# A change to a kernel

A Trainium2 kernel in Tile. Each change is traced through the code before it is run; then its result is given, and at the end why.

## The inputs

From the reference program:

~~~python
D_MODEL = 1024
BATCH = 1
SEQ = 2048
DEPTH = 1
GRID_W = 64
MIX_WIDTH = 2 * D_MODEL
HG_WIDTH = MIX_WIDTH // 2
HG_HEAD_DIM = 128
HG_HEADS = HG_WIDTH // HG_HEAD_DIM
HG_CHUNK = 32
NA_WIDTH = MIX_WIDTH - HG_WIDTH
NA_HEAD_DIM = 64
NA_HEADS = NA_WIDTH // NA_HEAD_DIM
NA_ROWS_MAX = 8
NA_KC = 16
NA_SPAN = 2 * NA_KC
IN_COLS = 5 * HG_WIDTH + 4 * NA_WIDTH
ADA_COLS = 3 * D_MODEL
DEEPNORM_ALPHA = (2 * DEPTH) ** 0.25
DEEPNORM_BETA = (8 * DEPTH) ** -0.25
LN_EPS = 1e-5
RMS_EPS = 1e-6
kernel_name = "hymba_hgrn2_natten_deepnorm_encoder"
_drawn_inputs = setup_inputs
def setup_inputs(seed: int = 0) -> dict:
    key = jax.random.key(seed)
    ks = jax.random.split(key, 12)
    f32 = jnp.float32
    x = jax.random.normal(ks[0], (BATCH, SEQ, D_MODEL), f32)
    c = jax.random.normal(ks[1], (BATCH, D_MODEL), f32)
    ada_w = jax.random.normal(ks[2], (DEPTH, D_MODEL, ADA_COLS), f32) * D_MODEL ** -0.5
    ada_b = jax.random.normal(ks[3], (DEPTH, ADA_COLS), f32) * 0.02
    w_in = jax.random.normal(ks[4], (DEPTH, D_MODEL, IN_COLS), f32) * D_MODEL ** -0.5
    lb_logits = jax.random.normal(ks[5], (2, DEPTH, HG_WIDTH), f32)
    hg_norm_g = 1.0 + 0.02 * jax.random.normal(ks[6], (DEPTH, HG_HEAD_DIM), f32)
    rpb = jax.random.normal(ks[7], (DEPTH, NA_HEADS, 2 * NA_ROWS_MAX - 1, 2 * NA_KC - 1), f32) * 0.1
    w_out = jax.random.normal(ks[8], (DEPTH, MIX_WIDTH, D_MODEL), f32) * (MIX_WIDTH ** -0.5 * DEEPNORM_BETA)
    ln_g = 1.0 + 0.02 * jax.random.normal(ks[9], (DEPTH, D_MODEL), f32)
    ln_b = 0.02 * jax.random.normal(ks[10], (DEPTH, D_MODEL), f32)
    return {"x": x, "c": c, "ada_w": ada_w, "ada_b": ada_b, "w_in": w_in, "lb_logits": lb_logits,
            "hg_norm_g": hg_norm_g, "rpb": rpb, "w_out": w_out, "ln_g": ln_g, "ln_b": ln_b}
def setup_inputs(seed=0):
    import zlib
    import numpy as np
    out = dict(_drawn_inputs(seed))
    spreads = {}
    factors = {'ada_b': 4.584, 'hg_norm_g': 68.912, 'rpb': 62.222, 'ln_g': 22.032, 'ln_b': 23.242}
    for name, (base, spread) in spreads.items():
        noise = np.random.default_rng([zlib.crc32(name.encode()), seed]).standard_normal(out[name].shape)
        drawn = base * np.exp(spread * noise) if base else spread * noise
        out[name] = __import__('jax').numpy.asarray(drawn.astype(out[name].dtype))
    for name, factor in factors.items():
        out[name] = (out[name] * factor).astype(out[name].dtype)
    return out
~~~

## The kernel

This version passes the check below.

~~~python
import math
from contextlib import ExitStack, contextmanager
import concourse.bass as bass
import concourse.tile as tile
from concourse import mybir
from concourse.masks import make_identity
from concourse._compat import with_exitstack
F32 = mybir.dt.float32
F32R = mybir.dt.float32r
U32 = mybir.dt.uint32
AF = mybir.ActivationFunctionType
ALU = mybir.AluOpType
PSUM = bass.MemoryType.PSUM
D = 1024
SEQ = 2048
P = 128
KT = D // P
HALF = 1024
GRP = 512
NHEAD = 8
NPAIR = 8
GW = 64
BIG = -1.0e30
ECAP = 1.0e18
ALPHA = 2.0 ** 0.25
LN_EPS = 1e-5
PRI = 1500
RMS_EPS = 1e-6
KS = (0, 8, 24, 32)
@with_exitstack
def body(ctx: ExitStack, tc: tile.TileContext, t):
    nc = tc.nc
    dve, act, pool, pe = nc.vector, nc.scalar, nc.gpsimd, nc.tensor
    dma = nc.sync.dma_start
    x, out = t["x"], t["out"]
    cp = ctx.enter_context(tc.tile_pool(name="cp", bufs=1))
    pp = ctx.enter_context(tc.tile_pool(name="pp", bufs=2, space=PSUM))
    main = ctx.enter_context(ExitStack())
    hp = main.enter_context(tc.tile_pool(name="hp", bufs=1))
    wp = main.enter_context(tc.tile_pool(name="wp", bufs=2))
    sh = main.enter_context(tc.tile_pool(name="sh", bufs=2))
    cur = {}
    @contextmanager
    def psum_phase(name, psb, pmap={}):
        with tc.tile_pool(name="p" + name, bufs=1, space=PSUM, reuse_waits="tile") as q:
            cur.update(psum=q, ps=psb, map=pmap)
            yield
    @contextmanager
    def phase(name, bufs, smap={}):
        with tc.tile_pool(name=name, bufs=1, reuse_waits="tile") as p:
            cur.update(pool=p, bufs=bufs, smap=smap, lo=pool if name[0] == "h" else dve)
            yield
    def dram(name, shape, dt=F32):
        if name in t:
            return t[name]
        return nc.dram_tensor(name, shape, dt, kind="Internal").ap()
    yq = [dram(f"yq{i}", (P, 4, SEQ)) for i in range(4)]
    yT = [yq[i // 4][:, i % 4, :] for i in range(16)]
    gate_d = dram("gate_d", (8, P))
    hs = [dram(f"hs{k}", (P, 2, HALF)) for k in range(KT)]
    op_d = [dram(f"op{i}", (P, HALF)) for i in range(NHEAD)]
    qb_d = [dram(f"qb{i}", (P, HALF)) for i in range(NHEAD)]
    sg_d = [dram(f"sgd{i}", (P, HALF)) for i in range(NHEAD)]
    nq_d = [dram(f"nq{i}", (P, 512)) for i in range(NPAIR)]
    nk_d = [dram(f"nk{i}", (P, 768)) for i in range(NPAIR)]
    nv_d = [dram(f"nv{i}", (P, 768)) for i in range(NPAIR)]
    ng_d = [dram(f"ng{i}", (P, 512)) for i in range(NPAIR)]
    tedge = dram("tedge", (NPAIR, 3, 16, 15, 2, 32))
    tint = dram("tint", (NPAIR, 3, 16, 22, 2, 32))
    cnt = [0]
    def nm(s):
        cnt[0] += 1
        return f"{s}_{cnt[0]}"
    def tl(tag, dt=F32, shape=None):
        if tag in cur["smap"]:
            tag = cur["smap"][tag]
            return sh.tile([P, 512], dt, tag=tag, name=nm(tag), bufs=SH[tag])
        return cur["pool"].tile([P, 512] if shape is None else shape, dt, tag=tag, name=nm(tag), bufs=cur["bufs"].get(tag, 1))
    def short(dt=F32):
        return tl("s", dt)
    def ps(tag="mx"):
        if tag == "pj":
            return pp.tile([P, 512], F32, tag=tag, name=nm("pj"))
        tag = cur["map"].get(tag, tag)
        return cur["psum"].tile([P, 512], F32, tag=tag, name=nm("ps"), bufs=cur["ps"][tag])
    act.preload_act_table_set("natural_log_exp_and_others")
    ident = cp.tile([P, P], F32, name="ident")
    make_identity(nc, ident)
    ones = cp.tile([P, P], F32R, name="ones")
    pool.memset(ones.bitcast(F32), 1.0)
    eps_ln = cp.tile([P, 1], F32, name="eps_ln")
    pool.memset(eps_ln, LN_EPS)
    eps_rms = cp.tile([P, 1], F32, name="eps_rms")
    pool.memset(eps_rms, RMS_EPS)
    adab = cp.tile([P, 24], F32, name="adab")
    dma(adab, t["ada_b"])
    shift = cp.tile([P, KT], F32, name="shift")
    scale1 = cp.tile([P, KT], F32, name="scale1")
    gatec = cp.tile([P, KT], F32, name="gatec")
    mod = {}
    def mod_init():
        c = mod["c"] = tl("cb", shape=[P, D])
        dma(c, t["c"].to_broadcast([P, D]))
        r = tl("ada", shape=[P, D])
        act.activation(r, c, AF.Exp, scale=-1.0)
        sigmoid(r)
        dve.tensor_mul(c, c, r)
    def modcol(j, dst, plus):
        w = tl("ada", shape=[P, D])
        dma(w, t["ada_w"][j])
        s = cp.tile([P, 1], F32, tag="mods", name=nm("mods"), bufs=4)
        if plus and j < 8 + MODP:
            pool.tensor_tensor(w, w, mod["c"], op=ALU.mult)
            act.activation(w, w, AF.Copy, accum_out=s)
        else:
            dve.tensor_tensor_reduce(w, w, mod["c"], scale=1.0, scalar=0.0, op0=ALU.mult, op1=ALU.add, accum_out=s)
        dve.scalar_tensor_tensor(dst, s, plus, adab[:, j:j + 1], op0=ALU.add, op1=ALU.add)
    def modgate():
        for m in range(8):
            modcol(16 + m, gatec[:, m:m + 1], 0.0)
        dma(gate_d.rearrange("m p -> p m"), gatec)
    def rstd_of(dst, var, epst, scale, newton=True):
        n = dst.shape[1]
        v = cp.tile([P, n], F32, tag="rs_v", name=nm("v"), bufs=4)
        dve.tensor_scalar(v, var, scale, epst, op0=ALU.mult, op1=ALU.add)
        l = cp.tile([P, n], F32, tag="rs_l", name=nm("l"), bufs=4)
        act.activation(l, v, AF.Ln)
        act.activation(dst, l, AF.Exp, scale=-0.5)
        dve.tensor_mul(l, dst, dst)
        dve.tensor_mul(l, l, v)
        dve.tensor_scalar(l, l, -0.5, 1.5, op0=ALU.mult, op1=ALU.add)
        dve.tensor_mul(dst, dst, l)
    def ln_tile(src, dst, on_act=0):
        st = cp.tile([P, 2, 6], F32, tag="bnst", name=nm("bnst"), bufs=4)
        for i in range(2):
            dve.bn_stats(st[:, i, :], src[i])
        mv = cp.tile([P, 2], F32, tag="bnmv", name=nm("bnmv"), bufs=4)
        dve.bn_aggr(mv, st)
        r = cp.tile([P, 1], F32, tag="bnr", name=nm("bnr"), bufs=4)
        rstd_of(r, mv[:, 1:2], LN_EPS, 1.0)
        if on_act:
            b = cp.tile([P, 1], F32, tag="bnr", name=nm("bnr"), bufs=4)
            dve.scalar_tensor_tensor(b, mv[:, 0:1], -1.0, r, op0=ALU.mult, op1=ALU.mult)
        for i in range(2):
            if i < on_act:
                act.activation(dst[i], src[i], AF.Identity, scale=r, bias=b)
            else:
                dve.tensor_scalar(dst[i], src[i], mv[:, 0:1], r, op0=ALU.subtract, op1=ALU.mult)
    def xhat_tiles(g):
        xs = []
        for i in range(4):
            xt = [tl("x"), tl("x")]
            r0 = g * GRP + i * P
            for a in range(2):
                dma(xt[a], x[r0:r0 + P, a * 512:(a + 1) * 512])
            ln_tile(xt, xt, ONACT)
            xs.append(xt)
        return xs
    def h_piece(xs, k, hi, lo, e_lo):
        pt = ps("pt")
        for i in range(4):
            pe.transpose(pt[:, i * P:(i + 1) * P], xs[i][k // 4][:, (k % 4) * P:(k % 4 + 1) * P], ident)
        tmp = short()
        act.activation(tmp, pt, AF.Identity, scale=scale1[:, k:k + 1], bias=shift[:, k:k + 1])
        dve.tensor_copy(hi, tmp)
        e_lo.tensor_tensor(lo, tmp, hi, op=ALU.subtract)
    hts = {}
    RL = 1
    ONACT = 2
    MODP = 4
    def h_alloc():
        for g in range(2):
            for k in range(KT):
                for s in range(2):
                    hts[g, k, s] = hp.tile([P, GRP], F32R, tag=f"h{g}_{k}_{s}", name=nm("h"))
    def load_split(src, nb, alloc=None, pri=PRI):
        his, los = [], []
        with tc.high_priority(offset=pri):
            for i in range(nb):
                raw = wp.tile([P, 512], F32, tag="wraw", name=nm("wr"))
                dma(raw, src(i))
                if alloc:
                    hi, lo = alloc("wh"), alloc("wl")
                else:
                    hi = wp.tile([P, 512], F32R, tag="whi", name=nm("wh"), bufs=3)
                    lo = wp.tile([P, 512], F32R, tag="wlo", name=nm("wl"), bufs=3)
                act.activation(hi, raw, AF.Copy)
                (cur["lo"] if not alloc or i else pool).tensor_tensor(lo, raw, hi, op=ALU.subtract)
                his.append(hi)
                los.append(lo)
        return his, los
    def proj_mm(pz, his, los, g, k):
        wh = his[k // 4][:, (k % 4) * P:(k % 4 + 1) * P]
        wl = los[k // 4][:, (k % 4) * P:(k % 4 + 1) * P]
        for n, (a, b) in enumerate(((wh, hts[g, k, 0]), (wh, hts[g, k, 1]), (wl, hts[g, k, 0]))):
            pe.matmul(pz, a, b, start=(k == 0 and n == 0), stop=(k == KT - 1 and n == 2))
    def proj(ct):
        wv = t["w_in"][ct]
        his, los = load_split(lambda i: wv[:, i * 512:(i + 1) * 512], 2)
        for g in range(2):
            pz = ps("pj")
            for k in range(KT):
                proj_mm(pz, his, los, g, k)
            yield pz
    lbt = cp.tile([P, 16], F32, name="lbt")
    l1m = cp.tile([P, 16], F32, name="l1m")
    def lower_bounds():
        lg = cp.tile([P, 16], F32, name="lbl")
        dma(lg, t["lb_logits"])
        dve.tensor_tensor(lbt, lg, lg, op=ALU.subtract)
        act.activation(lbt, lbt, AF.Exp)
        dve.reciprocal(lg, lbt)
        dve.tensor_mul(lbt, lbt, lg)
        dve.tensor_tensor(lbt, lbt, lbt, op=ALU.subtract)
        dve.tensor_scalar(l1m, lbt, -1.0, 1.0, op0=ALU.mult, op1=ALU.add)
        act.activation(l1m, l1m, AF.Ln)
    normg = cp.tile([P, 1], F32, name="normg")
    dma(normg, t["hg_norm_g"])
    sfb, pdb, pd_i, msk = [], [], [0], {}
    def hgrn_init():
        p = cur["pool"]
        for n, shape in (("mska", [P, P]), ("mskd", [P, 2, 32]), ("msks", [P, 32])):
            msk[n] = p.tile(shape, F32, tag=n, name=n)
            dma(msk[n], t[n])
        for i in range(2):
            b = p.tile([P, 2 * P], F32, tag=f"pdb{i}", name=f"pdb{i}")
            pool.memset(b, 0.0)
            pdb.append(b)
        for u in range(NHEAD):
            sfb.append(p.tile([P, P], F32, tag=f"sfb{u}", name=f"sfb{u}"))
    def sigmoid(e):
        dve.tensor_scalar_min(e, e, ECAP)
        act.activation(e, e, AF.Ln, bias=1.0)
        act.activation(e, e, AF.Exp, scale=-1.0)
    def rms_out(u, g, o_sb, sg, tok):
        sq = tl("t")
        act.activation(sq, o_sb, AF.Square)
        pss = ps("ss")
        sh_ = tl("rh", F32R)
        dve.tensor_copy(sh_, sq)
        pe.matmul(pss, ones, sh_, start=True, stop=False)
        sl_ = tl("rl", F32R)
        (pool if RL else dve).tensor_tensor(sl_, sq, sh_, op=ALU.subtract)
        pe.matmul(pss, ones, sl_, start=False, stop=True)
        r = tl("t")
        act.activation(r, pss, AF.Ln, scale=1.0 / 128.0, bias=eps_rms)
        act.activation(r, r, AF.Exp, scale=-0.5)
        dve.tensor_mul(r, r, o_sb)
        yv = tl("t")
        pool.tensor_tensor(yv, r, sg, op=ALU.mult)
        dma(yT[u][:, tok:tok + 512], yv)
    def v4(tl, b):
        return tl.rearrange("p (n c) -> p n c", c=b)
    def hgrn_proj(u, half):
        st = {"e": {}, "q": [], "vt": [], "sg": []}
        for d, c0 in ((0, 2048), (1, 3072)):
            pz = list(proj((c0 + u * P) // P))
            with tc.high_priority(offset=PRI):
                for g in range(2):
                    e = tl("e")
                    act.activation(e, pz[g], AF.Exp, scale=-1.0)
                    st["e"][d, g] = e
        pq = list(proj(u))
        with tc.high_priority(offset=PRI):
            for g in range(2):
                q = tl("q")
                dve.tensor_copy(q, pq[g])
                st["q"].append(q)
        pi = list(proj((1024 + u * P) // P))
        with tc.high_priority(offset=PRI):
            for g in range(2):
                v = tl("vt")
                act.activation(v, pi[g], AF.Copy)
                st["vt"].append(v)
        pg = list(proj((4096 + u * P) // P))
        for g in range(2):
            with tc.high_priority(offset=PRI):
                gt = tl("gt")
                act.activation(gt, pg[g], AF.Copy, scale=normg[:, 0:1])
                r = tl("gt")
                act.activation(r, pg[g], AF.Exp, scale=-1.0)
            sigmoid(r)
            sg = tl("sg")
            pool.tensor_tensor(sg, gt, r, op=ALU.mult)
            st["sg"].append(sg)
        return st
    def hgrn(u, half, st):
        zs, qs, vts, sgs = st["e"], st["q"], st["vt"], st["sg"]
        S = {}
        if half == 1:
            S[0, 0] = sfb[u]
        ubs, decs, qibs, os_, vs = {}, {}, {}, {}, {}
        decb_all = tl("decb", shape=[P, 8])
        for g in range(2):
            q, vt = qs[g], vts[g]
            pv = ps("tr")
            for b in range(4):
                pe.transpose(pv[:, b * P:(b + 1) * P], vt[:, b * P:(b + 1) * P], ident)
            v = tl("v")
            act.activation(v, pv, AF.Copy)
            cs, ks = {}, {}
            for d in range(2):
                col = d * 8 + u
                e = zs[d, g]
                dve.tensor_scalar_min(e, e, ECAP)
                L = tl("g")
                act.activation(L, e, AF.Ln, bias=1.0)
                c = tl("c")
                act.activation(c, e, AF.Ln, scale=lbt[:, col:col + 1], bias=1.0)
                r = tl("g")
                act.activation(r, L, AF.Exp, scale=-1.0, bias=l1m[:, col:col + 1])
                k = e
                pool.tensor_tensor(k, e, r, op=ALU.mult)
                for b in range(4):
                    lo, hi = b * P, (b + 1) * P
                    if d == 0:
                        sl = slice(lo, hi)
                    else:
                        sl = slice(hi - 1, lo - 1 if lo else None, -1)
                    dve.tensor_tensor_scan(c[:, sl], c[:, sl], L[:, sl], 0.0, op0=ALU.add, op1=ALU.subtract)
                cs[d], ks[d] = c, k
            us = {}
            for d in range(2):
                c, k = cs[d], ks[d]
                last = 127 if d == 0 else 0
                ei = tl("ei")
                act.activation(ei, c, AF.Exp)
                dec = tl("dec", shape=[P, 4])
                dve.tensor_copy(dec, v4(ei, P)[:, :, last])
                decs[d, g] = dec
                if d == 1:
                    dve.tensor_copy(decb_all[:, g * 4:g * 4 + 4], v4(ei, P)[:, :, last])
                qi = tl(f"qi{d}")
                dve.tensor_mul(qi, q, ei)
                qibs[d, g] = qi
                de = tl("de")
                pool.tensor_tensor(v4(de, P), v4(c, P)[:, :, last:last + 1].to_broadcast([P, 4, P]), v4(c, P), op=ALU.subtract)
                act.activation(de, de, AF.Exp)
                dve.tensor_mul(de, k, de)
                pk = ps("tr")
                for b in range(4):
                    pe.transpose(pk[:, b * P:(b + 1) * P], de[:, b * P:(b + 1) * P], ident)
                ke = tl("ke")
                act.activation(ke, pk, AF.Copy)
                pu = ps("pu")
                for b in range(4):
                    pe.matmul(pu[:, b * P:(b + 1) * P], ke[:, b * P:(b + 1) * P], v[:, b * P:(b + 1) * P], start=True, stop=True)
                if d == 0:
                    for b in range(4):
                        bb = g * 4 + b
                        if half == 0 and bb == 7:
                            sn = sfb[u]
                        else:
                            sn = tl("Sf", shape=[P, P])
                        if (0, bb) in S:
                            dve.scalar_tensor_tensor(sn, S[0, bb], dec[:, b:b + 1], pu[:, b * P:(b + 1) * P], op0=ALU.mult, op1=ALU.add)
                        else:
                            dve.tensor_copy(sn, pu[:, b * P:(b + 1) * P])
                        S[0, bb + 1] = sn
                else:
                    if g == 0:
                        ub = tl("ub")
                        act.activation(ub, pu, AF.Copy)
                        ubs[g] = ub
                    else:
                        ubs[g] = pu
            pb = ps("pb")
            pa = ps("pa")
            for d in range(2):
                c, k = cs[d], ks[d]
                mid = 7 if d == 0 else 8
                d0 = tl("d0")
                dve.tensor_tensor(v4(d0, 16), v4(c, 16), v4(c, 16)[:, :, mid:mid + 1].to_broadcast([P, 32, 16]), op=ALU.subtract)
                eq = tl("d0")
                act.activation(eq, d0, AF.Exp)
                act.activation(d0, d0, AF.Exp, scale=-1.0)
                dve.tensor_mul(eq, eq, q)
                pool.tensor_tensor(d0, d0, k, op=ALU.mult)
                for b in range(4):
                    for j in range(4):
                        o0 = b * P + j * 32
                        dst = pb[j * 32:(j + 1) * 32, d * P + b * 32:d * P + (b + 1) * 32]
                        pe.matmul(dst, d0[:, o0:o0 + 32], eq[:, o0:o0 + 32], start=True, stop=True, skip_group_check=True, tile_position=(0, j * 32))
            for w in (16, 32, 64):
                n2 = 512 // (2 * w)
                xq, xk = tl("x"), tl("x")
                cv = {d: cs[d].rearrange("p (n s c) -> p n s c", s=2, c=w) for d in range(2)}
                kv = {d: ks[d].rearrange("p (n s c) -> p n s c", s=2, c=w) for d in range(2)}
                xqv = xq.rearrange("p (n s c) -> p n s c", s=2, c=w)
                xkv = xk.rearrange("p (n s c) -> p n s c", s=2, c=w)
                rf = cv[0][:, :, 0, w - 1:w].to_broadcast([P, n2, w])
                rb = cv[1][:, :, 1, 0:1].to_broadcast([P, n2, w])
                dve.tensor_tensor(xkv[:, :, 0, :], rf, cv[0][:, :, 0, :], op=ALU.subtract)
                dve.tensor_tensor(xqv[:, :, 1, :], cv[0][:, :, 1, :], rf, op=ALU.subtract)
                pool.tensor_tensor(xkv[:, :, 1, :], rb, cv[1][:, :, 1, :], op=ALU.subtract)
                pool.tensor_tensor(xqv[:, :, 0, :], cv[1][:, :, 0, :], rb, op=ALU.subtract)
                act.activation(xk, xk, AF.Exp)
                act.activation(xq, xq, AF.Exp)
                dve.tensor_mul(xkv[:, :, 0, :], xkv[:, :, 0, :], kv[0][:, :, 0, :])
                dve.tensor_mul(xkv[:, :, 1, :], xkv[:, :, 1, :], kv[1][:, :, 1, :])
                dve.tensor_mul(xq, xq, q)
                for b in range(4):
                    m = max(w, 32)
                    for j in range(P // m):
                        s0 = j * m
                        t0 = s0 if w == 16 else (j ^ 1) * m
                        pe.matmul(pa[s0:s0 + m, b * P + t0:b * P + t0 + m], xk[:, b * P + s0:b * P + s0 + m],
                                  xq[:, b * P + t0:b * P + t0 + m], start=True, stop=True, skip_group_check=True, tile_position=(0, s0))
            pm = tl("pm")
            dve.copy_predicated(v4(pm, P), msk["mska"].rearrange("p (o c) -> p o c", o=1).to_broadcast([P, 4, P]).bitcast(U32), v4(pa, P))
            pd = pdb[pd_i[0] % 2]
            pd_i[0] += 1
            for d in range(2):
                dve.copy_predicated(v4(pd[:, d * P:(d + 1) * P], 32), msk["mskd"][:, d:d + 1, :].to_broadcast([P, 4, 32]).bitcast(U32), v4(pb[:, d * P:(d + 1) * P], 32))
            ps_ = tl("pd", shape=[P, P])
            dve.tensor_tensor(ps_, pd[:, 0:P], pd[:, P:2 * P], op=ALU.add)
            for j in range(4):
                sl = slice(j * 32, (j + 1) * 32)
                dve.copy_predicated(v4(pm, P)[sl, :, sl], msk["msks"][sl].rearrange("p (o c) -> p o c", o=1).to_broadcast([32, 4, 32]).bitcast(U32), v4(ps_, 32)[sl])
            po = ps("po")
            for b in range(4):
                sl = slice(b * P, (b + 1) * P)
                bb = g * 4 + b
                has_f = (0, bb) in S
                has_b = not (g == 1 and b == 3)
                pe.matmul(po[:, sl], v[:, sl], pm[:, sl], start=(b == 0), stop=not (has_f or has_b), skip_group_check=True)
                if has_f:
                    pe.matmul(po[:, sl], S[0, bb], qibs[0, g][:, sl], start=False, stop=not has_b, skip_group_check=True)
            os_[g] = po
        R = None
        if half == 0:
            ds_ = tl("dsuf", shape=[P, 8])
            pool.memset(ds_[:, 7:8], 1.0)
            for b in range(6, -1, -1):
                dve.tensor_mul(ds_[:, b:b + 1], ds_[:, b + 1:b + 2], decb_all[:, b + 1:b + 2])
        for g in (1, 0):
            po = os_[g]
            for b in range(3, -1, -1):
                sl = slice(b * P, (b + 1) * P)
                if R is not None:
                    pe.matmul(po[:, sl], R, qibs[1, g][:, sl], start=False, stop=True, skip_group_check=True)
                if half == 0 and g == 0 and b == 0:
                    break
                rn = tl("Sb", shape=[P, P])
                if R is None:
                    dve.tensor_copy(rn, ubs[g][:, sl])
                else:
                    dve.scalar_tensor_tensor(rn, R, decs[1, g][:, b:b + 1], ubs[g][:, sl], op0=ALU.mult, op1=ALU.add)
                R = rn
            ob = tl("t")
            act.activation(ob, po, AF.Copy)
            tk = slice(g * 512, (g + 1) * 512)
            if half == 0:
                dma(op_d[u][:, tk], ob)
                dma(sg_d[u][:, tk], sgs[g])
                qb = tl("t")
                for b in range(4):
                    sl = slice(b * P, (b + 1) * P)
                    pool.tensor_scalar(qb[:, sl], qibs[1, g][:, sl], ds_[:, g * 4 + b:g * 4 + b + 1], 1.0, op0=ALU.mult, op1=ALU.mult)
                dma(qb_d[u][:, tk], qb)
            else:
                rms_out(u, g, ob, sgs[g], HALF + g * 512)
        if half == 1:
            for g in range(2):
                tk = slice(g * 512, (g + 1) * 512)
                qb, o1, sg = tl("cl"), tl("cl"), tl("cl")
                dma(qb, qb_d[u][:, tk])
                dma(o1, op_d[u][:, tk])
                dma(sg, sg_d[u][:, tk])
                po = ps("pc")
                pe.matmul(po, R, qb, start=True, stop=True)
                dve.tensor_tensor(o1, po, o1, op=ALU.add)
                rms_out(u, g, o1, sg, g * 512)
    def bias_fill():
        bigt = tl("s")[:, 0:448]
        pool.memset(bigt, BIG)
        rows = tint.rearrange("a j q r h k -> (a j q) (r h k)").rearrange("(x y) m -> y x m", y=P)
        src = bigt.rearrange("p (o m) -> p o m", o=1).to_broadcast([P, 3, 448])
        dma(rows[:, :, 0:448], src)
        dma(rows[:, :, 960:1408], src)
    def bias_tables(hg):
        rp = cp.tile([120, 31], F32, tag="rp", name=nm("rp"))
        dma(rp, t["rpb"][hg])
        nbt = tl("nb", shape=[P, 1536])
        pool.memset(nbt, BIG)
        def put(j, i0, i1, kc0, dk, s0, ds):
            n = i1 - i0
            o = j * 512 + i0 * 32 + kc0
            dst = bass.AP(nbt.tensor, nbt[:, o:o + 1].offset, [[nbt.ap[0][0], 120], [32 + dk, n], [1, 16]])
            src = bass.AP(rp.tensor, rp[:, s0:s0 + 1].offset, [list(rp.ap[0]), [ds, n], [1, 16]])
            dve.tensor_scalar(dst, src, 8.0, None, op0=ALU.mult)
        put(0, 0, 9, 0, 0, 15, -1)
        put(0, 9, 16, 1, 1, 7, 0)
        put(1, 0, 16, 0, 1, 7, 0)
        put(2, 0, 8, 8, 1, 7, 0)
        put(2, 8, 16, 16, 0, 7, -1)
        for h8 in range(8):
            p, hh = (hg * 8 + h8) // 2, h8 % 2
            src = nbt[h8 * 15 + 3:h8 * 15 + 11].rearrange("p (q k) -> p q k", k=32)
            dma(tint[p].rearrange("j q r h k -> r (j q) h k")[7:15, :, hh, :], src)
            src = nbt[h8 * 15:(h8 + 1) * 15].rearrange("p (q k) -> p q k", k=32)
            dma(tedge[p].rearrange("j q r h k -> r (j q) h k")[:, :, hh, :], src)
    JT = (0, 1, 1, 2)
    def table_ap(tab, nrow, jt, nq, row0, n):
        base = tab[jt, 0, row0, 0, 0:1]
        return bass.AP(tab.tensor, base.offset, [[64, nq], [nrow * 64, 16], [1, n * 64]])
    def load_bias(p, j, kind):
        bt = tl("bias", shape=[P, 15, 2, 32])
        bf = bt.rearrange("p a h k -> p (a h k)")
        jt = JT[j]
        if kind == "mid":
            dma(bf, table_ap(tint[p], 22, jt, 8, 0, 15))
        elif kind == "top":
            dma(bf[0:64, 0:11 * 64], table_ap(tint[p], 22, jt, 4, 4, 11))
            dma(bf[64:128, 0:8 * 64], table_ap(tedge[p], 15, jt, 4, 4, 8))
            pool.memset(bf[64:128, 8 * 64:11 * 64], BIG)
        else:
            pool.memset(bf[0:64, 0:4 * 64], BIG)
            dma(bf[0:64, 4 * 64:12 * 64], table_ap(tedge[p], 15, jt, 4, 0, 8))
            dma(bf[64:128, 0:12 * 64], table_ap(tint[p], 22, jt, 4, 4, 12))
        return bt
    pbuf, pb_i = [], [0]
    def natten_init(n):
        pbuf.clear()
        for i in range(n):
            b = tl("pbuf")
            pool.memset(b[:, 352:512], 0.0)
            pbuf.append(b)
    NCOL = (("q", 5120), ("k", 6144), ("v", 7168), ("g", 8192))
    def evac(pt):
        raw = tl("raw")
        with tc.high_priority(offset=PRI):
            act.activation(raw, pt, AF.Copy)
        return raw
    def natten_mm(p):
        return {n: [evac(z) for z in proj((c + p * P) // P)] for n, c in NCOL}
    def natten_post(p, half, raws):
        for st in natten_stages(p, half, raws):
            pass
        return st
    def natten_steps(p, half):
        raws = {}
        stages = natten_stages(p, half, raws)
        for n, c in NCOL:
            raws[n] = []
            for z in proj((c + p * P) // P):
                raws[n].append(evac(z))
                yield None
            yield next(stages)
    def natten_stages(p, half, raws):
        st = {"Q": {}, "V": {}, "sg": {}}
        def back(src, n0, n1):
            raw = tl("bk")
            dma(raw[:, 0:n1 - n0], src[:, n0:n1])
            return raw
        def gate_of(raw, R):
            sg = tl("sg")
            act.activation(sg, raw, AF.Exp, scale=-1.0)
            sigmoid(sg)
            pool.tensor_tensor(sg, raw, sg, op=ALU.mult)
            st["sg"][R] = sg
        def put_q(raw, R):
            a, b = tl("Q", F32R), tl("Q", F32R)
            rv = raw.rearrange("p (r j c) -> p j r c", j=4, c=16)[:, :, ::-1, :]
            av = a.rearrange("p (j r c) -> p j r c", j=4, c=16)
            bv = b.rearrange("p (j r c) -> p j r c", j=4, c=16)
            dve.tensor_copy(av[0:64], rv[0:64])
            dve.tensor_copy(bv[64:128], rv[64:128])
            dve.tensor_tensor(av[64:128], rv[0:64], av[0:64], op=ALU.subtract)
            dve.tensor_tensor(bv[0:64], rv[64:128], bv[64:128], op=ALU.subtract)
            st["Q"][R] = (a, b)
        r0, r1 = raws["q"]
        if half == 0:
            put_q(r0, 0)
            dma(nq_d[p], r1)
        else:
            put_q(back(nq_d[p], 0, 512), 1)
            put_q(r0, 2)
            put_q(r1, 3)
        yield st
        rows = ((0, 8), (8, 16), (16, 24), (24, 28)) if half else ((0, 12),)
        st["K"] = [(a, b, *(tl(f"{n}{i}", F32R, [P, (b - a) * GW]) for n in ("KA", "KB", "KL"))) for i, (a, b) in enumerate(rows)]
        def put_k(raw, n, off):
            for a, b, KA, KB, KL in st["K"]:
                o0, o1 = max(off, a * GW), min(off + n, b * GW)
                if o0 >= o1:
                    continue
                o, i = slice(o0 - a * GW, o1 - a * GW), slice(o0 - off, o1 - off)
                dve.tensor_copy(KA[0:64, o], raw[0:64, i])
                dve.tensor_copy(KB[64:128, o], raw[64:128, i])
                act.activation(KA[64:128, o], KA[0:64, o], AF.Copy)
                act.activation(KB[0:64, o], KB[64:128, o], AF.Copy)
                pool.tensor_tensor(KL[0:64, o], raw[0:64, i], KA[0:64, o], op=ALU.subtract)
                pool.tensor_tensor(KL[64:128, o], raw[64:128, i], KB[64:128, o], op=ALU.subtract)
        r0, r1 = raws["k"]
        if half == 0:
            put_k(r0, 512, 0)
            dma(nk_d[p][:, 0:256], r0[:, 256:512])
            put_k(r1, 256, 512)
            dma(nk_d[p][:, 256:768], r1)
        else:
            put_k(back(nk_d[p], 0, 512), 512, 0)
            put_k(back(nk_d[p], 512, 768), 256, 512)
            put_k(r0, 512, 768)
            put_k(r1, 512, 1280)
        yield st
        def put_v(raw, n, chunk):
            nr = n // GW
            rv = raw[:, 0:n].rearrange("p (r c) -> p r c", c=GW)
            ws = []
            for ks_, st_ in ((0, 32), (8, 16)):
                w = tl("vw1" if ks_ else "vw0")
                wv = w.rearrange("p (w r c) -> p w r c", w=2, c=32)[:, :, 0:nr, :]
                src = bass.AP(rv.tensor, rv[:, 0, ks_:ks_ + 1].offset, [list(rv.ap[0]), [st_, 2], [GW, nr], [1, 32]])
                (dve if ks_ else pool).tensor_scalar(wv, src, 1.0, 1.0, op0=ALU.mult, op1=ALU.mult)
                ws.append(w)
            for c in range(nr // 4):
                pv = ps("pt")
                for j in range(4):
                    w, i = ((ws[0], 0), (ws[1], 0), (ws[1], 1), (ws[0], 1))[j]
                    o = i * 256 + c * P
                    pe.transpose(pv[:, j * P:(j + 1) * P], w[:, o:o + P], ident)
                vt = tl("V2" if chunk + c > 4 else "V")
                act.activation(vt, pv, AF.Copy)
                st["V"][chunk + c] = vt
        r0, r1 = raws["v"]
        if half == 0:
            put_v(r0, 512, 0)
            dma(nv_d[p][:, 0:256], r0[:, 256:512])
            put_v(r1, 256, 2)
            dma(nv_d[p][:, 256:768], r1)
        else:
            put_v(back(nv_d[p], 0, 512), 512, 0)
            put_v(back(nv_d[p], 512, 768), 256, 2)
            put_v(r0, 512, 3)
            put_v(r1, 512, 5)
        yield st
        r0, r1 = raws["g"]
        if half == 0:
            gate_of(r0, 0)
            dma(ng_d[p], r1)
        else:
            gate_of(back(ng_d[p], 0, 512), 1)
            gate_of(r0, 2)
            gate_of(r1, 3)
        yield st
    def natten(p, half, st, fill=lambda: None):
        r_base = 4 if half else 0
        KS_, QS, V, sgs = st["K"], st["Q"], st["V"], st["sg"]
        po = {}
        def tiles(R, j, bt):
            k0, nr = ((0, 11), (4, 15), (12, 15), (20, 12))[R]
            nk = nr * 32
            nch = (nk + P - 1) // P
            pts = []
            scs = [ps("sc"), ps("sc")]
            for lo_ in range(2):
                for a, b, *Ks in KS_:
                    r0, r1 = max(a, k0 - r_base), min(b, k0 - r_base + nr)
                    if r0 >= r1:
                        continue
                    for hh in range(2):
                        qv = QS[R][hh][:, j * P:(j + 1) * P]
                        hs_ = slice(hh * 64, hh * 64 + 64)
                        kv = Ks[2 if lo_ else hh].rearrange("p (r c) -> p r c", c=GW)[:, r0 - a:r1 - a, KS[j]:KS[j] + 32]
                        so = scs[hh][:, (r0 - k0 + r_base) * 32:(r1 - k0 + r_base) * 32]
                        if lo_:
                            pe.matmul(so, qv[hs_], kv[hs_], start=False, stop=True, skip_group_check=True)
                        else:
                            pe.matmul(so, qv, kv, start=r0 == k0 - r_base, stop=False, skip_group_check=True)
            for hh in range(2):
                sc = scs[hh]
                s = pbuf[pb_i[0] % len(pbuf)]
                pb_i[0] += 1
                mx = cp.tile([P, 3], F32, tag="mx", name=nm("mx"), bufs=6)
                dve.tensor_tensor_reduce(s[:, 0:nk].rearrange("p (r c) -> p r c", c=32), sc[:, 0:nk].rearrange("p (r c) -> p r c", c=32),
                                         bt[:, 0:nr, hh, :], scale=-0.125, scalar=3.0e38, op0=ALU.add, op1=ALU.min, accum_out=mx[:, 0:1])
                act.activation(s[:, 0:nk], s[:, 0:nk], AF.Exp, scale=-1.0, bias=mx[:, 0:1], accum_out=mx[:, 1:2])
                dve.reciprocal(mx[:, 2:3], mx[:, 1:2])
                pool.tensor_scalar(s[:, 0:nk], s[:, 0:nk], mx[:, 2:3], 1.0, op0=ALU.mult, op1=ALU.mult)
                ptp = ps("pt")
                for c in range(nch):
                    pe.transpose(ptp[:, c * P:(c + 1) * P], s[:, c * P:(c + 1) * P], ident)
                pt = tl("pt")
                if hh == 0:
                    dve.tensor_copy(pt[:, 0:nch * P], ptp[:, 0:nch * P])
                else:
                    act.activation(pt[:, 0:nch * P], ptp[:, 0:nch * P], AF.Copy)
                pts.append(pt)
            c0 = (k0 - r_base) // 4
            for c in range(nch):
                for hh in range(2):
                    hs_ = slice(hh * 64, hh * 64 + 64)
                    pe.matmul(po[R][hs_, j * P:(j + 1) * P], V[c0 + c][:, j * P + hh * 64:j * P + hh * 64 + 64], pts[hh][:, c * P:(c + 1) * P],
                              start=(c == 0), stop=(c == nch - 1), skip_group_check=True, tile_position=(0, hh * 64))
        def finish(R):
            yv = tl("yv")
            y4 = yv.rearrange("p (r j c) -> p j r c", j=4, c=16)
            o4 = po[R].rearrange("p (j r c) -> p j r c", j=4, c=16)[:, :, ::-1, :]
            s4 = sgs[R].rearrange("p (r j c) -> p j r c", j=4, c=16)
            for j in range(4):
                dve.tensor_tensor(y4[:, j], o4[:, j], s4[:, j], op=ALU.mult)
            dma(yT[8 + p][:, R * 512:(R + 1) * 512], yv)
        if half == 0:
            po[0] = ps("po")
            for j in range(4):
                tiles(0, j, load_bias(p, j, "top"))
            finish(0)
        else:
            po[1], po[2] = ps("po"), ps("po")
            for j in range(4):
                bt = load_bias(p, j, "mid")
                tiles(1, j, bt)
                fill()
                tiles(2, j, bt)
                fill()
            finish(1)
            finish(2)
            po[3] = ps("po")
            for j in range(4):
                tiles(3, j, load_bias(p, j, "bot"))
                fill()
            finish(3)
    SH = {"e": 8, "q": 4, "vt": 2, "gt": 2, "sg": 4}
    HPS = ({"tr": 1, "pu": 1, "pa": 1, "pb": 1, "po": 2}, {"ss": "po", "pc": "po"})
    NPS = {"sc": 2, "pt": 2, "po": 2}
    HB = {"c": 4, "qi0": 1, "qi1": 3, "v": 2, "pm": 1, "ub": 1, "Sf": 6, "Sb": 5, "pd": 1, "dec": 4, "decb": 1, "dsuf": 1, "g": 4, "ei": 1, "de": 2, "ke": 1, "d0": 4, "x": 4, "t": 3, "cl": 3, "rh": 1, "rl": 1}
    SB_ = {"cb": 1, "ada": 5, "x": 16, "w3": 4, "nb": 2}
    NB0 = {"V": 5, "pbuf": 5, "pt": 4, "yv": 1, "bias": 3, "x": 8, "s": 4}
    NB1 = {"V": 6, "pbuf": 6, "pt": 4, "yv": 1, "bias": 3, "Q": 9}
    SMS = {"raw": "e", "s": "sg", "w1": "q", "w2": "vt", "w2l": "gt"}
    SM0 = {"raw": "e", "Q": "q", "sg": "sg", "vw0": "vt", "vw1": "gt", "e": "e", "q": "q", "vt": "vt", "gt": "gt"}
    SMH = {"e": "e", "q": "q", "vt": "vt", "gt": "gt", "sg": "sg", "raw": "e"}
    SM1 = {"raw": "e", "sg": "sg", "vw0": "vt", "vw1": "vt", "bk": "gt", "V2": "q"}
    def startup():
        mod_init()
        xs = {0: xhat_tiles(0)}
        ws = []
        for i, (n, c) in enumerate(NCOL):
            if i == 2:
                xs[1] = xhat_tiles(1)
            wv = t["w_in"][c // P]
            ws.append(load_split(lambda a: wv[:, a * 512:(a + 1) * 512], 2, (lambda a: tl("w2l" if i == 2 and a == "wl" else f"w{i}", F32R)) if i else None, 0))
        acc = {(0, 0): ps("pj"), (1, 0): ps("pj"), (2, 0): ps("sc"), (3, 0): ps("sc"), (0, 1): ps("po"), (1, 1): ps("po")}
        for k in range(KT):
            modcol(k, shift[:, k:k + 1], 0.0)
            modcol(8 + k, scale1[:, k:k + 1], 1.0)
            for g in range(2):
                h_piece(xs[g], k, hts[g, k, 0], hts[g, k, 1], pool)
            for (i, g), pz in acc.items():
                proj_mm(pz, *ws[i], g, k)
        raws = {n: [None, None] for n, _ in NCOL}
        for i, g in ((0, 0), (1, 0), (0, 1), (1, 1), (2, 0), (3, 0)):
            raws[NCOL[i][0]][g] = evac(acc[i, g])
        for i in (2, 3):
            pz = ps("pj")
            for k in range(KT):
                proj_mm(pz, *ws[i], 1, k)
            raws[NCOL[i][0]][1] = evac(pz)
        modgate()
        return raws
    def n0_hook(u):
        if u in (2, 4):
            g = (u - 2) // 2
            xs = xhat_tiles(2 + g)
            for k in range(KT):
                a, b = short(F32R), short(F32R)
                h_piece(xs, k, a, b, pool)
                dma(hs[k][:, 0, g * GRP:(g + 1) * GRP], a.bitcast(F32))
                dma(hs[k][:, 1, g * GRP:(g + 1) * GRP], b.bitcast(F32))
    def mixers(pj, mix, half, st, nxt, hook=None):
        for u in range(8):
            mix(u, half, st)
            if hook:
                hook(u)
            st = pj(u + 1, half) if u < 7 else nxt()
        return st
    def natten_proj(p, half):
        return natten_post(p, half, natten_mm(p))
    h_alloc()
    with psum_phase("n0", NPS):
        with phase("st", SB_, SMS):
            raws = startup()
            bias_fill()
            bias_tables(0)
            bias_tables(1)
            lower_bounds()
        with phase("n0", NB0, SM0):
            natten_init(5)
            st = mixers(natten_proj, natten, 0, natten_post(0, 0, raws), lambda: hgrn_proj(0, 0), n0_hook)
    def half1():
        h_alloc()
        for g in range(2):
            for k in range(KT):
                for s in range(2):
                    dma(hts[g, k, s].bitcast(F32), hs[k][:, s, g * GRP:(g + 1) * GRP])
        return hgrn_proj(0, 1)
    with psum_phase("h", *HPS), phase("h", HB, SMH):
        hgrn_init()
        st = mixers(hgrn_proj, hgrn, 0, st, half1)
        raws = mixers(hgrn_proj, hgrn, 1, st, lambda: natten_mm(0))
    wo, parts = {}, {}
    def load_wo(k, n, hi, lo, eng):
        raw = wp.tile([P, 512], F32, tag="wraw", name=nm("wr")) if k < 8 else tl("wr")
        dma(raw, t["w_out"][k * P:(k + 1) * P, n * 512:(n + 1) * 512])
        act.activation(hi, raw, AF.Copy)
        eng.tensor_tensor(lo, raw, hi, op=ALU.subtract)
        wo[k, n] = (hi, lo)
    def y_load(tt, q, alloc=None):
        raw = wp.tile([P, 512], F32, tag="wraw", name=nm("yr"))
        dma(raw.rearrange("p (a b) -> p a b", b=P), yq[q][:, :, tt * P:(tt + 1) * P])
        if alloc:
            hi, lo = alloc(), alloc()
        else:
            hi = wp.tile([P, 512], F32R, tag="whi", name=nm("yh"), bufs=3)
            lo = wp.tile([P, 512], F32R, tag="wlo", name=nm("yl"), bufs=3)
        act.activation(hi, raw, AF.Copy)
        pool.tensor_tensor(lo, raw, hi, op=ALU.subtract)
        return hi, lo
    def y_mm(pz, n, q, yhl, i, first, last):
        kk = slice(i * P, (i + 1) * P)
        yh, yl = yhl
        wh, wl = wo[q * 4 + i, n]
        pe.matmul(pz, yh[:, kk], wh, start=first, stop=False)
        pe.matmul(pz, yh[:, kk], wl, start=False, stop=False)
        pe.matmul(pz, yl[:, kk], wh, start=False, stop=last)
    def out_part(tt, pz, q0, q1, s0, s1):
        for q in range(q0, q1):
            yhl = y_load(tt, q)
            for i in range(4):
                for n in range(2):
                    y_mm(pz[n], n, q, yhl, i, q == s0 and i == 0, q == s1 - 1 and i == 3)
    def out_early(tt):
        pz = [ps("pj"), ps("pj")]
        out_part(tt, pz, 0, 2, 0, 2)
        parts[tt] = [evac(z) for z in pz]
    def out_last(tt, pz):
        yhl = [y_load(tt, q, lambda: tl("yl", F32R)) for q in range(4)]
        for n in range(2):
            for q in range(4):
                for i in range(4):
                    y_mm(pz[n], n, q, yhl[q], i, q == 0 and i == 0, q == 3 and i == 3)
    def out_fin(tt, pz, lng, lnb, gt):
        tk = slice(tt * P, (tt + 1) * P)
        xt = [tl("xt"), tl("xt")]
        st = cp.tile([P, 2, 6], F32, tag="bnst", name=nm("bnst"), bufs=4)
        for n in range(2):
            dma(xt[n], x[tk, n * 512:(n + 1) * 512])
        for n in range(2):
            tmp = tl("tmp")
            if tt in parts:
                dve.tensor_tensor(tmp, pz[n], parts[tt][n], op=ALU.add)
                dve.tensor_tensor(tmp, tmp, gt[n], op=ALU.mult)
            else:
                dve.tensor_tensor(tmp, pz[n], gt[n], op=ALU.mult)
            dve.scalar_tensor_tensor(xt[n], xt[n], ALPHA, tmp, op0=ALU.mult, op1=ALU.add)
            dve.bn_stats(st[:, n, :], xt[n])
        mv = cp.tile([P, 2], F32, tag="bnmv", name=nm("bnmv"), bufs=4)
        dve.bn_aggr(mv, st)
        r = cp.tile([P, 1], F32, tag="bnr", name=nm("bnr"), bufs=4)
        rstd_of(r, mv[:, 1:2], LN_EPS, 1.0)
        for n in range(2):
            dve.scalar_tensor_tensor(xt[n], xt[n], mv[:, 0:1], lng[n], op0=ALU.subtract, op1=ALU.mult)
        for n in range(2):
            dve.scalar_tensor_tensor(xt[n], xt[n], r, lnb[n], op0=ALU.mult, op1=ALU.add)
            dma(out[tk, n * 512:(n + 1) * 512], xt[n])
    NE = 3
    with psum_phase("n1", NPS), phase("n1", NB1, SM1):
        natten_init(6)
        st = natten_post(0, 1, raws)
        for u in range(8):
            steps = natten_steps(u + 1, 1) if u < 7 else iter(())
            nxt = [None]
            def fill():
                nxt[0] = next(steps, nxt[0]) or nxt[0]
            natten(u, 1, st, fill)
            st = nxt[0]
        for k in range(8):
            for n in range(2):
                hi, lo = (hp.tile([P, GRP], F32R, tag=f"h{n}_{k}_{s}", name=nm("wo")) for s in range(2))
                load_wo(k, n, hi, lo, pool if n else dve)
        for tt in range(NE):
            out_early(tt)
    OB = {"xt": 6}
    SMO = {"raw": "e", "yl": "e", "lnc": "sg", "lnd": "gt", "tmp": "vt", "wr": "q"}
    with psum_phase("wo", {"mx": 6}), phase("wo", OB, SMO):
        pzs = {}
        for tt in (NE, NE + 1):
            pzs[tt] = [ps("mx"), ps("mx")]
            out_part(tt, pzs[tt], 0, 2, 0, 4)
        for k in range(8, 16):
            for n in range(2):
                load_wo(k, n, tl(f"wh{k}_{n}", F32R), tl(f"wl{k}_{n}", F32R), pool if n else dve)
        cst = []
        gate_row = gate_d.rearrange("m p -> (m p)").rearrange("(o n) -> o n", o=1)
        for src, tag in ((t["ln_g"], "lnc"), (t["ln_b"], "lnc"), (gate_row, "lnd")):
            cst.append([tl(tag), tl(tag)])
            for i in range(2):
                dma(cst[-1][i], src[:, i * 512:(i + 1) * 512].to_broadcast([P, 512]))
        for tt in (NE, NE + 1):
            out_part(tt, pzs[tt], 2, 4, 0, 4)
            out_fin(tt, pzs[tt], *cst)
        for tt in range(NE):
            pz = [ps("mx"), ps("mx")]
            out_part(tt, pz, 2, 4, 2, 4)
            out_fin(tt, pz, *cst)
        for tt in range(NE + 2, 16):
            pz = [ps("mx"), ps("mx")]
            if tt < 15:
                out_part(tt, pz, 0, 4, 0, 4)
            else:
                out_last(tt, pz)
            out_fin(tt, pz, *cst)
def _arrays(inp):
    import numpy as np
    f = {k: np.asarray(v) for k, v in inp.items()}
    a = {}
    a["x"] = f["x"].reshape(SEQ, D)
    a["c"] = f["c"].reshape(1, D)
    a["ada_w"] = f["ada_w"].reshape(D, 24, P).transpose(1, 2, 0)
    a["ada_b"] = f["ada_b"].reshape(24, P).T
    a["w_in"] = f["w_in"].reshape(KT, P, 72, P).transpose(2, 1, 0, 3).reshape(72, P, D)
    a["lb_logits"] = f["lb_logits"].reshape(16, P).T
    a["hg_norm_g"] = f["hg_norm_g"].reshape(P, 1)
    a["rpb"] = f["rpb"].reshape(2, 120, 31)
    a["w_out"] = f["w_out"].reshape(2 * D, D)
    a["ln_g"] = f["ln_g"].reshape(1, D)
    a["ln_b"] = f["ln_b"].reshape(1, D)
    s = np.arange(P)
    i, j = s[:, None], s[None, :]
    a["mska"] = (i // 16 != j // 16).astype(np.float32)
    i, j = s[:, None] % 32, np.arange(32)[None, :]
    same = i // 16 == j // 16
    a["mskd"] = np.stack([same & (i <= j), same & (i >= j)], 1).astype(np.float32)
    a["msks"] = same.astype(np.float32)
    return {k: np.ascontiguousarray(v) for k, v in a.items()}
def kernel(**inputs):
    import concourse.bacc as _bacc
    from concourse.bass_utils import run_bass_kernel_spmd as _run
    nc = _bacc.Bacc("TRN2", target_bir_lowering=False, num_devices=1)
    arrays, t = {}, {}
    for name, a in _arrays(inputs).items():
        arrays[f"in_{name}"] = a
        t[name] = nc.dram_tensor(f"in_{name}", a.shape, mybir.dt.from_np(a.dtype), kind="ExternalInput").ap()
    t["out"] = nc.dram_tensor("out_0", (SEQ, D), F32, kind="ExternalOutput").ap()
    with tile.TileContext(nc, schedule_with_timeline_sim=True) as tc:
        body(tc, t)
    r = _run(nc, [arrays], core_ids=[0])
    return r.results[0]["out_0"].reshape(1, SEQ, D)
~~~

## The check

Each version is built for the chip and then run in the instruction-level simulator with its race detector on. The run must end, and the outputs must be finite and agree with the reference within bounds. A version can fail by a data race, a semaphore race, a deadlock, NaN or inf, wrong values, a read of memory that it has not written, or a refusal by the build. The simulator fills memory that was never written with NaN and refuses most reads of bytes that still belong to an earlier tile. Tile gives a tile its slot at its first write; tiles of one tag take their slots in the order in which the code first writes them, while other ready work may be reordered; a deadlock over slots is found when the kernel is built.

## Change 1, to the kernel above

~~~diff
--- before.py
+++ after.py
@@ -721,7 +721,7 @@
                 tiles(3, j, load_bias(p, j, "bot"))
                 fill()
             finish(3)
-    SH = {"e": 8, "q": 4, "vt": 2, "gt": 2, "sg": 4}
+    SH = {"e": 8, "q": 4, "vt": 2, "gt": 2, "sg": 3}
     HPS = ({"tr": 1, "pu": 1, "pa": 1, "pb": 1, "po": 2}, {"ss": "po", "pc": "po"})
     NPS = {"sc": 2, "pt": 2, "po": 2}
     HB = {"c": 4, "qi0": 1, "qi1": 3, "v": 2, "pm": 1, "ub": 1, "Sf": 6, "Sb": 5, "pd": 1, "dec": 4, "decb": 1, "dsuf": 1, "g": 4, "ei": 1, "de": 2, "ke": 1, "d0": 4, "x": 4, "t": 3, "cl": 3, "rh": 1, "rl": 1}
~~~

### Trace

1. The single hunk lowers `SH["sg"]` from 4 to 3. It touches the tag "sg" of pool `sh`, [128, 512] 4-byte tiles, reached through `sh.tile(..., bufs=SH[tag])`. The maps that lead there are SMS (`"s": "sg"`), SM0, SMH and SM1 (`"sg": "sg"`), and SMO (`"lnc": "sg"`). No shape, index or PSUM bank changes, and SBUF use falls by 2 KiB a partition.

2. Phase "st". `h_piece` takes `tmp = short()`, writes it by `act.activation`, and reads it by `dve.tensor_copy(hi, tmp)` and `e_lo.tensor_tensor(lo, tmp, hi, ...)`. There are 16 such tiles, each released by readers that need no later "sg" tile. `bias_fill` takes one more, `bigt`, read by two DMAs. One slot would carry this phase, so 3 are enough.

3. Phase "n0". With half 0, `gate_of(r0, 0)` makes one tile per pair, last read in `finish(0)`. In SM0 "s" is not mapped, so `n0_hook` uses the phase pool. For u = 0..6 the tile of pair u+1 follows that of pair u, whose readers do not need it. At u = 7, `hgrn_proj(0, 0)` adds two tiles while pair 7's may still be live: 1 + 2 = 3, which fits.

4. Phase "h". `hgrn_proj` makes two tiles per head. In half 0 they are released by `dma(sg_d[u][:, tk], sgs[g])`, in half 1 by `pool.tensor_tensor(yv, r, sg, op=ALU.mult)` in `rms_out`. Head u holds slots for g = 0 and 1; head u+1 takes the third slot and its second tile waits for a release. Does that release need anything of head u+1? `mix(u, half, st)` is written before `pj(u + 1, half)` and reads only `st` of head u, so the wait ends. The reloaded `sg` in the half 1 tail has tag "cl" and does not count.

5. Phase "n1". Pair u holds three tiles, R = 1, 2, 3, which fills all 3 slots. The generator for pair u+1 yields 3 times per column group, 12 in all, and `natten` calls `fill()` 8 + 4 = 12 times. The gate stage runs at the 12th call, after `finish(1)` and `finish(2)` but before `finish(3)`. New tiles R = 1 and 2 take the slots freed by those two. The new R = 3 tile waits for `finish(3)` of pair u. Does `finish(3)` need the waiting tile? It reads `po[3]` and `sgs[3]` of pair u and writes `yv`, none of which come from the gate stage. With 4 slots the count was 1 + 3 = 4, without a wait; with 3 there is one wait that resolves. The first trip, `natten_post(0, 1, raws)`, needs the two tiles of head 7 released, and `hgrn(7, 1)` does this independently. At u = 7 `steps` is empty.

6. Phase "wo". The loop `for src, tag in ((t["ln_g"], "lnc"), (t["ln_b"], "lnc"), (gate_row, "lnd"))` runs `cst.append([tl(tag), tl(tag)])`. That gives lng[0], lng[1], lnb[0], lnb[1]: four tiles of tag "sg", matching the old constant 4. The gate pair goes to "gt" with 2 slots. The first writes are DMAs in the order lng[0], lng[1], lnb[0], lnb[1]. The first three take the 3 slots once pair 7's gates are released. The DMA into lnb[1] needs one of these three to be released.

7. Can any be released before lnb[1] is read? Every `out_fin` call, 16 in all, reads `lng[n]` and `lnb[n]` for n = 0, 1. The calls run in the order tt = 3, 4, 0, 1, 2, 5..15, so the last readers of all three tiles lie in tt = 15. Each call takes `xt = [tl("xt"), tl("xt")]` with `OB = {"xt": 6}`. The tile xt[1] of a call is released only after `dve.scalar_tensor_tensor(xt[n], xt[n], r, lnb[n], ...)` at n = 1 and its store, which need lnb[1].

8. Running the "xt" slots: every xt[0] can finish, every xt[1] stays. After tt = 3, 4, 0, 1, 2 five slots are stuck. For tt = 5, xt[0] takes the sixth slot and finishes, since lnb[0] is present, and xt[1] then takes it at best. All 6 are stuck, and the xt tiles of tt = 6 to 15 never get a slot. The cycle is closed: lnb[1] waits for a release of lng[0], lng[1] or lnb[0], those wait for tt = 15, tt = 15 waits for an "xt" slot, and each held slot waits for lnb[1]. Reordering ready work cannot break it.

9. Steps 2 to 5 show only added waits that resolve. Steps 6 to 8 show four constants that must be live together in three slots, a cycle that holds on every schedule. No value is computed wrongly before it, as a slot deadlock is found when the kernel is built. The forecast is a deadlock reported at build, on the DMA into lnb[1].

Verdict before the run: it deadlocks (chance of passing: 2 in 100).

### Result

The version deadlocked.

~~~text
DeadlockException: Deadlock detected!
Tile sg_5476_27216 (needed by I-27218, InstDMACopy from kernel.py::899) is waiting for a slot of tag 'sg' of pool 'sh' (bufs=3); all of that tag's slots are held by sg_5473_27211, sg_5474_27212, sg_5475_27215.
Tile xt_5574_27812 (needed by I-27815, InstDMACopy from kernel.py::848) is waiting for a slot of tag 'xt' of pool 'wo' (bufs=6); all of that tag's slots are held by xt_5486_27284, xt_5501_27375, xt_5518_27468, xt_5535_27563, xt_5551_27657, xt_5552_27658.
Tile bnr_5557_27674 (needed by I-27679, InstActivation from kernel.py::128) is waiting for a slot of tag 'bnr' of pool 'cp' (bufs=4); all of that tag's slots are held by bnr_5491_27298, bnr_5506_27389, bnr_5523_27484, bnr_5540_27579.
Tile vt_5600_27970 (needed by I-27971, InstTensorTensor from kernel.py::855) is waiting for a slot of tag 'vt' of pool 'sh' (bufs=2); all of that tag's slots are held by vt_5577_27817, vt_5578_27821.
Tile ps_5652_28302 (needed by I-28310, InstMatmult from kernel.py::824) is waiting for a slot of tag 'mx' of pool 'pwo' (bufs=6); all of that tag's slots are held by ps_5583_27843, ps_5584_27844, ps_5606_27996, ps_5607_27997, ps_5629_28149, ps_5630_28150.
Tile yh_5664_28396 (needed by I-28398, InstActivation from kernel.py::817) is waiting for a slot of tag 'whi' of pool 'wp' (bufs=3); all of that tag's slots are held by yh_5655_28306, yh_5658_28336, yh_5661_28366.
Tile yr_5680_28487 (needed by I-28488, InstDMACopy from kernel.py::811) is waiting for a slot of tag 'wraw' of pool 'wp' (bufs=2); all of that tag's slots are held by yr_5663_28394, yr_5677_28457.
If the tiles on a line above must be live at the same time, raise bufs= for their tag or give some of them another tag.
  line 946, in kernel: with tile.TileContext(nc, schedule_with_timeline_sim=True) as tc:
~~~

## Trying a fix

Steps 6 to 8 found this. The message's `sg_5476_27216` is lnb[1]; `sg_5473_27211`, `sg_5474_27212` and `sg_5475_27215` are lng[0], lng[1] and lnb[0], filling `bufs=3`, with six "xt" tiles stuck behind. The `ln_b` pair needs other slots; "q" has four, free after the "wr" loads.

~~~diff
--- before.py
+++ after.py
@@ -883,5 +883,5 @@
             out_early(tt)
     OB = {"xt": 6}
-    SMO = {"raw": "e", "yl": "e", "lnc": "sg", "lnd": "gt", "tmp": "vt", "wr": "q"}
+    SMO = {"raw": "e", "yl": "e", "lnc": "sg", "lnb": "q", "lnd": "gt", "tmp": "vt", "wr": "q"}
     with psum_phase("wo", {"mx": 6}), phase("wo", OB, SMO):
         pzs = {}
@@ -894,5 +894,5 @@
         cst = []
         gate_row = gate_d.rearrange("m p -> (m p)").rearrange("(o n) -> o n", o=1)
-        for src, tag in ((t["ln_g"], "lnc"), (t["ln_b"], "lnc"), (gate_row, "lnd")):
+        for src, tag in ((t["ln_g"], "lnc"), (t["ln_b"], "lnb"), (gate_row, "lnd")):
             cst.append([tl(tag), tl(tag)])
             for i in range(2):
~~~

Tag "sg" then keeps two constants in three slots. The `ln_b` pair follows all 16 "wr" tiles in "q", whose readers need neither constant, and nothing takes "q" later, so holding two of four slots to the end blocks nobody. No space is added. "e" would not do, since `out_last` holds all eight. The remaining risk is a fault in an earlier phase, but the message lists waits of the last phase only. A pass is likely. Chance of passing: 93 in 100.

The patched version passed the check.

The run confirms that two "q" slots can hold the `ln_b` pair; it does not show a chip's behaviour, as the patched version was not run on one. The patch cures the fault and keeps `"sg": 3`. Its `ln_b` loads now take their slots after the "wr" tiles. "The `ln_b` pair needs other slots" is too strong: moving lnb[1] alone, say to an own tag in pool "wo", leaves three constants for three slots. ""e" would not do" is not shown either: the matmuls that read one "yl" pair in `out_last` need no other "yl" tile, and those of n = 1 may be moved ahead, so the eight need not all be live at once.

## Why change 1 failed

Tiles of one tag that must be live at once need that many slots; the rule comes from the code and from the message. Before the change `"sg": 4` gave each of the four constants that all 16 `out_fin` calls read its own slot.

The trace left out one link. Each call's `r` (tag "bnr") also stays held until `dve.scalar_tensor_tensor(xt[n], xt[n], r, lnb[n], ...)` runs at n = 1. Four calls fill the four "bnr" slots, so the fifth, tt = 2, gets no `r` and keeps both of its "xt" tiles. With the xt[1] tiles of the four earlier calls that makes six of six. The "vt", "mx", "whi" and "wraw" waits queue behind.

On a chip. The build stops while the instructions are being ordered, so no program exists and nothing reaches a chip.

The trace in hindsight. The real cause was reached in steps 6 and 7. Step 8 is partly false: "every xt[0] can finish" and "After tt = 3, 4, 0, 1, 2 five slots are stuck" overlook tag "bnr" (bufs=4). At tt = 2 both tiles stay, so 4 + 2 = 6 slots are held there. "For tt = 5, xt[0] takes the sixth slot and finishes" is false for the same reason. The message lists no wait from earlier phases, and the patched version passed with `"sg": 3` in all of them, which agrees with steps 2 to 5.

To carry over. When bufs is lowered for a tag that several phases share through maps, count in every phase the tiles that must be live together, above all constants loaded once and read by every trip of a later loop.
